# Transformer layer: two feed-forwards, two attention branches, merge, gated embedding

A Trainium2 kernel in raw Bass, and a series of changes to it. Each change is traced through the code, then its result is given.

The kernel runs one layer on 256 tokens as two tiles of 128. The sync engine streams weight blocks of two 128-row tiles into a ring of four raw slots; the scalar engine rounds each into w_hi, the vector engine subtracts to get w_lo, and the tensor engine adds three products per tile into PSUM, ordered by raw_full, hi_split, lo_split and multiplied. Activations are transposed through two turn banks and split in the same way, ordered by turned, turned_hi and turned_lo. gpsimd builds the masks, loads small operands and takes the roots for the norms, which sumsq_done, meansq_done and rstd_done order. The sync engine finally stores h to the output.

## The inputs

The reference program's inputs, by name, type and shape:

~~~text
x: float32 [1, 256, 2048]
p: float32 [1, 1, 256, 256]
ffn1_norm: float32 [1, 2048]
ffn1_w_gate: float32 [1, 2048, 5632]
ffn1_w_up: float32 [1, 2048, 5632]
ffn1_w_down: float32 [1, 5632, 2048]
mix_norm: float32 [1, 2048]
w_in: float32 [1, 2048, 6168]
fox_forget_bias: float32 [1, 8]
gla_gate_up: float32 [1, 16, 512]
gla_gate_bias: float32 [1, 512]
gla_head_norm: float32 [1, 256]
w_branch_fox: float32 [1, 1024, 2048]
w_branch_gla: float32 [1, 1024, 2048]
w_merge_gate: float32 [1, 2048, 4096]
b_merge_gate: float32 [1, 4096]
w_out: float32 [1, 2048, 2048]
ffn2_norm: float32 [1, 2048]
ffn2_w_gate: float32 [1, 2048, 5632]
ffn2_w_up: float32 [1, 2048, 5632]
ffn2_w_down: float32 [1, 5632, 2048]
ple_norm: float32 [1, 2048]
w_ple_proj: float32 [1, 256, 2048]
w_ple_gate: float32 [1, 2048, 2048]
final_norm: float32 [2048]
~~~

## The kernel

This version passes the check below. Parts that the changes do not touch are left out, as marked.

~~~python
from contextlib import ExitStack
import concourse.bass as bass
from concourse import mybir
P = 128
F32 = mybir.dt.float32
F32R = mybir.dt.float32r
ALU = mybir.AluOpType
ACT = mybir.ActivationFunctionType
AX_X = mybir.AxisListType.X
TOK = 256
TT = TOK // P
D = 2048
KD = D // P
FF = 5632
HALF_KT = (24, 20)
PLE = 256
HEADS = 8
DH = 128
GH = 4
DK = 128
DV = 256
RANK = 16
TAU = 16.0
CHUNK = 64
EPS = 1e-6
COLS = 512
BK = 2
RING = 4
NEG = -3.0e38
FQ, FK, FV, GQ, GK, GV, GR = 0, 8, 16, 24, 28, 32, 40
SLABS = 48
FLOG = 3 * HEADS * DH
GLA0 = FLOG + HEADS
GDOWN = GLA0 + 2 * GH * DK + 2 * GH * DV
THIN = HEADS + RANK
THIN_FOX = 32
PHASES = {
# ... lines 38 to 42 left out
PLE_GROUPS = (("E", 0, 0, "acc0"), ("E", 1, 1, "fox"), ("G", 0, 2, "acc2"), ("E", 2, 10, "fox"),
              ("G", 1, 11, "acc0"), ("E", 3, 19, "fox"), ("G", 2, 20, "acc2"), ("G", 3, 28, "acc0"))
TURNS = {"x": 8, "up1a": 12, "up1b": 10, "down1b": 8, "branch": 8, "out": 8,
# ... lines 46 to 57 left out
def build(nc, x, p, ffn1_norm, ffn1_w_gate, ffn1_w_up, ffn1_w_down, mix_norm, w_in,
# ... lines 59 to 61 left out
    BLOCK, GROUP, TURN, END = starts()
    x_tm = x[0].rearrange("(t p) d -> p t d", p=P)
    out_tm = out[0].rearrange("(t p) d -> p t d", p=P)
    with ExitStack() as ctx:
        def sb(name, shape, dt=F32):
            return ctx.enter_context(nc.sbuf_tensor(name, shape, dt))
        def shared(*views):
            size, made = 0, []
            for name, shape, dt in views:
                with nc.sbuf_tensor(name, shape, dt) as made_one:
# ... lines 72 to 78 left out
        def sem(name):
            return ctx.enter_context(nc.semaphore(name))
# ... lines 81 to 124 left out
        P_HI, P_LO = 2 * KD - 4, 2 * KD - 2
        acc = [ctx.enter_context(nc.psum_tensor(f"acc{i}", [P, COLS], F32)) for i in range(4)]
        turn_bank = [ctx.enter_context(nc.psum_tensor(f"turn{i}", [P, COLS], F32)) for i in range(2)]
        fox_bank = [ctx.enter_context(nc.psum_tensor(f"fox{i}", [P, COLS], F32)) for i in range(2)]
        raw_full = [sem(f"raw_full{i}") for i in range(RING)]
        hi_split = sem("hi_split")
        lo_split = sem("lo_split")
        multiplied = sem("multiplied")
        read_out = sem("read_out")
        turned = sem("turned")
        turned_hi = sem("turned_hi")
        turned_lo = sem("turned_lo")
        x_full = [sem(f"x_full{i}") for i in range(KD // BK)]
        first_gains_full, gains_full = sem("first_gains_full"), sem("gains_full")
        gains_turned, gains_ready = sem("gains_turned"), sem("gains_ready")
        ident_ready, consts = sem("ident_ready"), sem("consts")
        pool_chain = sem("pool_chain")
        silu_done = sem("silu_done")
        sumsq_done = sem("sumsq_done")
        meansq_done, rstd_done = sem("meansq_done"), sem("rstd_done")
# ... lines 145 to 157 left out
        gla_q_turned, gla_q_ready, gla_kv, gla_state = (sem(n) for n in ("gla_q_turned", "gla_q_ready", "gla_kv", "gla_state"))
        gla_read, gla_squares, gla_means, gla_rstds = (sem(n) for n in ("gla_read", "gla_squares", "gla_means", "gla_rstds"))
        gla_y, gla_y_turned, gla_y_hi, gla_y_lo = (sem(n) for n in ("gla_y", "gla_y_turned", "gla_y_hi", "gla_y_lo"))
        tail_full = sem("tail_full")
        embedded = sem("embedded")
        gained = sem("gained")
        out_ready_act, out_ready_dve, stored = sem("out_ready_act"), sem("out_ready_dve"), sem("stored")
        ple_banks = {"acc0": acc[0:2], "acc2": acc[2:4], "fox": fox_bank}
        def chunk_rows(c):
            return slice((c % 2) * CHUNK, (c % 2) * CHUNK + CHUNK), c // 2
        block = ctx.enter_context(nc.Block())
        @block.sync
        def _(sp):
            def slot_free(blk):
                sp.wait_ge(lo_split, blk - RING + 1)
            def load(blk, src):
                if blk >= RING:
                    slot_free(blk)
                sp.dma_start(raw[:, blk % RING, :, :], src.rearrange("(k p) c -> p k c", p=P))\
                  .then_inc(raw_full[blk % RING], 32)
            def load_pair(slot, j, w_gate, w_up, col):
                half = COLS // 2
                for w, at in ((w_gate, 0), (w_up, half)):
                    sp.dma_start(raw[:, slot, :, at:at + half],
                                 w[0, BK * P * j:BK * P * (j + 1), bass.ds(col, half)]
                                 .rearrange("(k p) c -> p k c", p=P)).then_inc(raw_full[slot], 16)
            def feed_forward(up, down, w_gate, w_up, w_down, kt0, kts):
                b, n = BLOCK[up], PHASES[up][0]
                first = 1 if b == 0 else 0
                if first:
                    for j in range(8):
                        piece = slice(BK * P * j, BK * P * (j + 1))
                        sp.dma_start(h[:, :, piece], x_tm[:, :, piece]).then_inc(x_full[j], 16)
                        if j >= RING:
                            slot_free(j)
                        load_pair(j % RING, j, w_gate, w_up, 0)
                with sp.Fori(first, n) as i:
                    for j in range(8):
                        slot_free(b + 8 * i + j)
                        load_pair(j % RING, j, w_gate, w_up, kt0 * P + i * (COLS // 2))
                b = BLOCK[down]
                for c in range(4):
                    for j in range(kts // BK):
                        r = (kt0 + BK * j) * P
                        load(b + c * (kts // BK) + j, w_down[0, r:r + BK * P, COLS * c:COLS * (c + 1)])
            def plain(blk, w, row, col):
                load(blk, w[0, row:row + BK * P, col:col + COLS])
            feed_forward("up1a", "down1a", ffn1_w_gate, ffn1_w_up, ffn1_w_down, 0, HALF_KT[0])
# ... lines 206 to 222 left out
            for kind, c, first, _ in PLE_GROUPS:
                if kind == "E":
                    plain(BLOCK["ple"] + first, w_ple_proj, 0, COLS * c)
                else:
                    for j in range(8):
                        plain(BLOCK["ple"] + first + j, w_ple_gate, BK * P * j, COLS * c)
            for n in range(2):
                for t, ready in ((1, out_ready_dve), (0, out_ready_act)):
                    sp.wait_ge(ready, n + 1)
                    at = n * (D // 2)
                    sp.dma_start(out_tm[:, t, at:at + D // 2], h[:, t, at:at + D // 2]).then_inc(stored, 16)
            sp.wait_ge(stored, 64)
        @block.gpsimd
        def _(pool):
            def select(ap, pattern, base, channel, fill, op=ALU.is_ge):
                nc.gpsimd.affine_select(out=ap, in_=ap, pattern=pattern, compare_op=op, fill=fill,
                                        base=base, channel_multiplier=channel).then_inc(pool_chain, 1)
            nc.gpsimd.memset(ident[:], 0.0).then_inc(pool_chain, 1)
            pool.wait_ge(pool_chain, 1)
            select(ident[:], [[-1, P]], 0, 1, 1.0, ALU.not_equal)
            pool.wait_ge(pool_chain, 2)
            nc.gpsimd.memset(meansq[:], 1.0).then_inc(ident_ready, 1)
            nc.gpsimd.memset(ones[:], 1.0).then_inc(pool_chain, 1)
            nc.gpsimd.memset(up_to[:], 1.0).then_inc(pool_chain, 1)
            nc.gpsimd.memset(later_in_chunk[:], 1.0).then_inc(pool_chain, 1)
            nc.gpsimd.memset(behind[:], 1.0).then_inc(pool_chain, 1)
            nc.gpsimd.memset(causal[:], 0.0).then_inc(pool_chain, 1)
            nc.gpsimd.memset(in_chunk[:], 1.0).then_inc(pool_chain, 1)
            nc.gpsimd.memset(down_t, 1.0).then_inc(pool_chain, 1)
            pool.wait_ge(pool_chain, 9)
            select(up_to[:], [[1, P]], 0, -1, 0.0)
            select(later_in_chunk[:], [[-1, P]], -1, 1, 0.0)
            select(behind[:], [[P, TT], [-1, TOK]], -1, 1, 0.0)
            select(causal[:, 0:P], [[-1, P]], 0, 1, NEG)
            select(causal[:, 2 * P:3 * P], [[-1, P]], 0, 1, NEG)
            select(in_chunk[:, 0:1], [[0, 1]], CHUNK - 1, -1, 0.0)
            select(in_chunk[:, 1:2], [[0, 1]], -CHUNK, 1, 0.0)
            pool.wait_ge(pool_chain, 16)
            nc.gpsimd.affine_select(out=later_in_chunk[:, 0:CHUNK], in_=later_in_chunk[:, 0:CHUNK], pattern=[[0, CHUNK]],
                                    compare_op=ALU.is_ge, fill=0.0, base=CHUNK - 1, channel_multiplier=-1).then_inc(consts, 1)
            nc.gpsimd.memset(y_r[:, 0:16, :].bitcast(F32), 0.0).then_inc(thin_zeroed, 1)
            pool.dma_start(forget_bias[:], fox_forget_bias[0:1, :].to_broadcast([P, HEADS])).then_inc(thin_full, 16)
            pool.dma_start(thin_raw[:, :, 0:HEADS],
                           w_in[0, :, FLOG:FLOG + HEADS].rearrange("(k p) c -> p k c", p=P)).then_inc(thin_full, 16)
            pool.dma_start(thin_raw[:, :, HEADS:THIN],
                           w_in[0, :, GDOWN:GDOWN + RANK].rearrange("(k p) c -> p k c", p=P)).then_inc(thin_full, 16)
            pool.dma_start(gate_up[0:RANK, :], gla_gate_up[0]).then_inc(thin_full, 16)
            pool.dma_start(gate_up[RANK:RANK + 1, :], gla_gate_bias[0:1, :]).then_inc(thin_full, 16)
            def root(n):
                pool.wait_ge(meansq_done, n + 1)
                nc.gpsimd.tensor_tensor(rstd[:], meansq[:], minus_half[:], ALU.pow).then_inc(rstd_done, 1)
            def load_bias(g):
                if g >= 2:
                    pool.wait_ge(read_out, GROUP["merge"] + g - 1)
                pool.dma_start(merge_bias[:, g % 2, :],
                               b_merge_gate[0:1, COLS * g:COLS * (g + 1)].to_broadcast([P, COLS]))\
                    .then_inc(bias_full[g % 2], 16)
            def mask_log_f(head):
                if head >= 2:
                    pool.wait_ge(fox_scored, head - 1)
                m = masked_log_f[:, head % 2, :, :]
                for n, (mask, t) in enumerate(((up_to, 0), (ones, 0), (up_to, 1))):
                    nc.gpsimd.tensor_scalar(m[:, n, :], mask[:], log_f[:, t, head:head + 1], None, ALU.mult)\
                        .then_inc(fox_masked, 1)
# ... lines 287 to 289 left out
            load_bias(1)
            pool.wait_ge(log_f_done, 1)
            mask_log_f(0)
            mask_log_f(1)
            for g in range(1, 8):
                if g % 2 == 0:
                    pool.wait_ge(gla_means, g // 2)
                    nc.gpsimd.tensor_tensor(gla_rstd[:], gla_meansq[:], minus_half[:], ALU.pow).then_inc(gla_rstds, 1)
                if g + 1 < 8:
                    load_bias(g + 1)
                    mask_log_f(g + 1)
            pool.wait_ge(gla_means, 4)
            nc.gpsimd.tensor_tensor(gla_rstd[:], gla_meansq[:], minus_half[:], ALU.pow).then_inc(gla_rstds, 1)
            root(2)
            pool.wait_ge(multiplied, BLOCK["down2b"])
            pool.dma_start(p_tm, p[0, 0].rearrange("(t p) c -> p t c", p=P)).then_inc(tail_full, 16)
            pool.dma_start(final_gain, final_norm.rearrange("(a d) -> a d", a=1).to_broadcast([P, D])).then_inc(tail_full, 16)
            root(3)
            root(4)
        @block.scalar
        def _(act):
            chain = [0]
            def after_own(ins):
                chain[0] += 1
                ins.then_inc(act_chain, 1)
                act.wait_ge(act_chain, chain[0])
            def split(blk, slot, full):
                act.wait_ge(raw_full[slot], 32 * full)
                if not isinstance(blk, int) or blk >= RING:
                    act.wait_ge(multiplied, blk - RING + 1)
                nc.scalar.activation(w_hi[:, slot, :, :], raw[:, slot, :, :], ACT.Copy).then_inc(hi_split, 1)
            def splits(blk, j0, j1, full=None):
                for j in range(j0, j1):
                    if full is None:
                        split(blk + j, (blk + j) % RING, (blk + j) // RING + 1)
                    else:
                        split(blk + j, j % RING, full + j // RING)
            def turn_gained(t, hi, kt, gain):
                act.wait_ge(turned, t + 1)
                for k in range(2):
                    last = nc.scalar.activation(hi[:, kt + k, :], turn_bank[t % 2][:, k * TOK:(k + 1) * TOK],
                                                ACT.Copy, scale=gains[:, gain + kt + k:gain + kt + k + 1])
                last.then_inc(turned_hi, 1)
            def turn_plain(t, bank, out_ap):
                act.wait_ge(turned, t + 1)
                nc.scalar.activation(out_ap, turn_bank[bank][:, :].rearrange("p (k c) -> p k c", k=2), ACT.Copy)\
                    .then_inc(turned_hi, 1)
            def square_tile(c, t):
                made = nc.scalar.activation(scratch[:, t, :], h[:, t, COLS * c:COLS * (c + 1)], ACT.Square,
                                            accum_out=sumsq[:, t, c:c + 1])
                if t == TT - 1:
                    made.then_inc(sumsq_done, 1)
            def square(c):
                for t in range(TT):
                    square_tile(c, t)
            def silu(g, first_bank, n):
                act.wait_ge(multiplied, g)
                for t in range(TT):
                    last = nc.scalar.activation(scratch[:, t, 0:TOK], acc[first_bank + t][:, 0:TOK], ACT.Silu,
                                                scale=rstd[:, t:t + 1])
                last.then_inc(silu_done, 1)
            def no_tail():
                pass
            def up_phase(name, norm, tail_out, tail_split):
# ... lines 354 to 358 left out
                splits(b, 6, 8)
                act.wait_ge(rstd_done, norm + 1)
                with act.Fori(0, n // 2 - 1) as i:
                    for s in range(2):
# ... lines 363 to 375 left out
            def turn_hidden(t, bank, group):
                turn_plain(t, bank, slab_r[:, bass.ds(BK * group, BK), :])
            def down_phase(up, down, kts, squares, hi=None, gain=None, turn_p=False):
                b, g, n, nb = BLOCK[down], GROUP[down], PHASES[up][0], kts // BK
                for c in range(4):
# ... lines 381 to 391 left out
                        turn_plain(TURN["p"], TURN["p"] % 2, y_r[:, P_HI:P_HI + 2, :])
            def turn_rows(name, c, hi, gain):
                act.wait_ge(read_out, GROUP[name] + c + 1)
                square(c)
                for k in range(2):
                    turn_gained(TURN[name] + 2 * c + k, hi, 4 * c + 2 * k, gain)
            act.dma_start(gains_rows[0:KD, :], ffn1_norm[0].rearrange("(k p) -> k p", p=P)).then_inc(first_gains_full, 16)
            act.dma_start(gains_rows[KD:2 * KD, :], mix_norm[0].rearrange("(k p) -> k p", p=P)).then_inc(gains_full, 16)
            act.dma_start(gains_rows[2 * KD:3 * KD, :], ffn2_norm[0].rearrange("(k p) -> k p", p=P)).then_inc(gains_full, 16)
            act.dma_start(gains_rows[3 * KD:4 * KD, :], ple_norm[0].rearrange("(k p) -> k p", p=P)).then_inc(gains_full, 16)
            act.dma_start(gains_rows[4 * KD:4 * KD + 2, :], gla_head_norm[0].rearrange("(k p) -> k p", p=P)).then_inc(gains_full, 16)
            act.wait_ge(ident_ready, 1)
            nc.scalar.activation(minus_half[:], meansq[:], ACT.Copy, scale=-0.5)
            b = BLOCK["up1a"]
            act.wait_ge(gains_ready, 1)
            turn_gained(0, x_hi, 0, 0)
            split(b, 0, 1)
            for j in range(1, 8):
                split(b + j, j % RING, j // RING + 1)
                turn_gained(j, x_hi, 2 * j, 0)
                for c, t in {2: [(0, 0)], 3: [(0, 1)], 4: [(1, 0)], 5: [(1, 1)], 6: [(2, 0), (2, 1)],
                             7: [(3, 0), (3, 1)]}.get(j, []):
                    if t == 0:
                        act.wait_ge(x_full[2 * c], 16)
                        act.wait_ge(x_full[2 * c + 1], 16)
                        if c > 0:
                            act.wait_ge(sumsq_done, c)
                    square_tile(c, t)
            n, t0 = PHASES["up1a"][0], TURN["up1a"]
            with act.Fori(0, n // 2 - 1) as i:
                for s in range(2):
                    start = b + 8 * (s + 1) + 16 * i
                    full = b // RING + 2 * (s + 1) + 4 * i + 1
                    splits(start, 0, 4, full)
                    act.wait_ge(rstd_done, 1)
                    silu(start, 2 * s, None)
                    splits(start, 4, 6, full)
                    turn_hidden(t0 + s + 2 * i, (t0 + s) % 2, s + 2 * i)
                    splits(start, 6, 8, full)
            start = b + 8 * (n - 1)
            splits(start, 0, 4)
# ... lines 433 to 439 left out
            b, g0 = BLOCK["project"], GROUP["project"]
            def project_out(after, bank, slab0, func=ACT.Copy):
                act.wait_ge(multiplied, after)
                for t in range(TT):
# ... lines 444 to 452 left out
            nc.scalar.activation(thin_hi[:, :, 0:RANK], thin_raw[:, :, HEADS:THIN], ACT.Copy)
            nc.scalar.activation(thin_hi[:, :, THIN_FOX:THIN_FOX + HEADS], thin_raw[:, :, 0:HEADS], ACT.Copy).then_inc(thin_hi_done, 1)
            act.wait_ge(rstd_done, 2)
            with act.Fori(0, 4) as i:
                for s in range(2):
# ... lines 458 to 492 left out
            def fox_qk_copy(head):
                act.wait_ge(fox_turned, head + 1)
                nc.scalar.activation(qk_t[:, 0:TOK], fox_bank[0][:, 0:TOK], ACT.Copy, scale=DH ** -0.5)
                nc.scalar.activation(qk_t[:, TOK:], fox_bank[0][:, TOK:], ACT.Copy).then_inc(fox_qk, 1)
            def fox_exponentials(head):
                act.wait_ge(fox_max, head + 1)
                for n, sl in enumerate((slice(0, P), slice(P, 3 * P))):
                    last = nc.scalar.activation(probs[:, sl], probs[:, sl], ACT.Exp, bias=neg_max[:, n:n + 1],
                                                accum_out=row_sum[:, n:n + 1])
                last.then_inc(fox_exp, 1)
            def fox_probs_copy(head):
                act.wait_ge(fox_probs_turned, head + 1)
                nc.scalar.activation(probs_t[:], fox_bank[0][:, 0:3 * P], ACT.Copy).then_inc(fox_probs_t, 1)
            def fox_result(head):
                act.wait_ge(fox_mixed, head + 1)
                nc.scalar.activation(slab_r[:, FQ + head, :], fox_bank[1][:, 0:TOK], ACT.Copy).then_inc(fox_y_hi, 1)
            def gla_queries(pair):
                act.wait_ge(gla_q_turned, pair + 1)
                nc.scalar.activation(gq_t[:], turn_bank[0][:, :].rearrange("p (h c) -> p h c", h=2), ACT.Copy,
                                     scale=DK ** -0.5).then_inc(gla_q_ready, 1)
            def gla_square(n):
                act.wait_ge(gla_read, 2 * n + 2)
                for hh in range(2):
                    last = nc.scalar.activation(scratch[:, hh, 0:DV], turn_bank[1][:, hh * DV:(hh + 1) * DV],
                                                ACT.Square, accum_out=gla_sumsq[:, hh:hh + 1])
                last.then_inc(gla_squares, 1)
# ... lines 519 to 549 left out
            def gate_sigmoid(n):
                nc.scalar.activation(gates[:, n, :, :], gates[:, n, :, :], ACT.Sigmoid).then_inc(sigmoid_done, 1)
            def turn_merged(c):
                for k in range(2):
                    t = TURN["branch"] + 2 * c + k
                    turn_plain(t, t % 2, x_hi[:, 4 * c + 2 * k:4 * c + 2 * k + 2, :])
# ... lines 556 to 593 left out
            def ple_gate(c):
                _, _, first, banks = next(x for x in PLE_GROUPS if x[:2] == ("G", c))
                if c > 0:
                    act.wait_ge(gained, TT * c)
                act.wait_ge(multiplied, BLOCK["ple"] + first + 8)
                for t in range(TT):
                    nc.scalar.activation(scratch[:, t, :], ple_banks[banks][t][:, :], ACT.Sigmoid,
                                         scale=rstd[:, t:t + 1]).then_inc(sigmoid_done, 1)
            def ple_embedding(c):
                _, _, first, banks = next(x for x in PLE_GROUPS if x[:2] == ("E", c))
                act.wait_ge(multiplied, BLOCK["ple"] + first + 1)
                for t in range(TT):
                    last = nc.scalar.activation(embedding[:, c, t, :], ple_banks[banks][t][:, :], ACT.Copy)
                last.then_inc(embedded, 1)
            def square_last(c):
                act.wait_ge(sumsq_done, 16 + c)
                for t in range(TT):
                    act.wait_ge(gained, 2 * c + t + 1)
                    last = nc.scalar.activation(turn_bank[t][:, :], h[:, t, COLS * c:COLS * (c + 1)], ACT.Square,
                                                accum_out=sumsq[:, t, c:c + 1])
                last.then_inc(sumsq_done, 1)
            b = BLOCK["ple"]
            splits(b, 0, 5)
# ... lines 617 to 620 left out
            splits(b, 6, 13)
            act.wait_ge(rstd_done, 4)
            ple_gate(0)
            splits(b, 13, 14)
# ... lines 625 to 632 left out
            square_last(1)
            splits(b, 25, 31)
            ple_gate(2)
            splits(b, 31, 33)
            square_last(2)
            splits(b, 33, 36)
            ple_gate(3)
            square_last(3)
            act.wait_ge(rstd_done, 5)
            for n in range(2):
                nc.scalar.activation(h[:, 0, D // 2 * n:D // 2 * (n + 1)].rearrange("p (c d) -> p c d", c=2),
                                     embedding[:, 2 * n:2 * n + 2, 0, :], ACT.Copy, scale=rstd[:, 0:1]).then_inc(out_ready_act, 1)
        @block.vector
        def _(dve):
            chain = [0]
            def after_own(ins):
                chain[0] += 1
                ins.then_inc(dve_chain, 1)
                dve.wait_ge(dve_chain, chain[0])
            def split(blk, slot):
                dve.wait_ge(hi_split, blk + 1)
                nc.vector.tensor_tensor(w_lo[:, slot, :, :], raw[:, slot, :, :], w_hi[:, slot, :, :].bitcast(F32),
                                        ALU.subtract).then_inc(lo_split, 1)
            def splits(blk, j0, j1, slot0=None):
                for j in range(j0, j1):
                    split(blk + j, (blk + j) % RING if slot0 is None else (slot0 + j) % RING)
            def turn_gained(t, hi, lo, kt, gain):
                dve.wait_ge(turned_hi, t + 1)
                for k in range(2):
                    last = nc.vector.scalar_tensor_tensor(
                        out=lo[:, kt + k, :], in0=turn_bank[t % 2][:, k * TOK:(k + 1) * TOK],
                        scalar=gains[:, gain + kt + k:gain + kt + k + 1], in1=hi[:, kt + k, :].bitcast(F32),
                        op0=ALU.mult, op1=ALU.subtract)
                last.then_inc(turned_lo, 1)
            def turn_plain(t, bank, hi_ap, lo_ap):
                dve.wait_ge(turned_hi, t + 1)
                nc.vector.tensor_tensor(lo_ap, turn_bank[bank][:, :].rearrange("p (k c) -> p k c", k=2),
                                        hi_ap.bitcast(F32), ALU.subtract).then_inc(turned_lo, 1)
            def mean_square(n):
                dve.wait_ge(sumsq_done, 4 * n + 4)
                after_own(nc.vector.tensor_reduce(meansq[:], sumsq[:], AX_X, ALU.add))
                nc.vector.tensor_scalar(meansq[:], meansq[:], 1.0 / D, EPS, ALU.mult, ALU.add).then_inc(meansq_done, 1)
            silus = [0]
            def hidden_out(silu_count, bank):
# ... lines 677 to 682 left out
            def turn_hidden(t, bank, group, kts):
                turn_plain(t, bank, slab_r[:, bass.ds(BK * group, BK), :], slab_r[:, bass.ds(kts + BK * group, BK), :])
            def up_groups(name, kts):
                b, n, t0, s0 = BLOCK[name], PHASES[name][0], TURN[name], silus[0]
                with dve.Fori(0, n // 2 - 1) as i:
                    for s in range(2):
                        start = b + 8 * (s + 1) + 16 * i
                        splits(start, 0, 4, 0)
                        hidden_out(s0 + s + 1 + 2 * i, 2 * s)
                        splits(start, 4, 6, 0)
                        turn_hidden(t0 + s + 2 * i, (t0 + s) % 2, s + 2 * i, kts)
                        splits(start, 6, 8, 0)
                start = b + 8 * (n - 1)
                splits(start, 0, 4)
                hidden_out(s0 + n - 1, 0)
                splits(start, 4, 6)
                turn_hidden(t0 + n - 2, (t0 + n) % 2, n - 2, kts)
                splits(start, 6, 8)
                silus[0] += n
# ... lines 702 to 708 left out
            def turn_rows(name, c, hi, lo, gain):
                for k in range(2):
                    turn_gained(TURN[name] + 2 * c + k, hi, lo, 4 * c + 2 * k, gain)
            def down_groups(up, down, kts, hi=None, lo=None, gain=None, turn_p=False):
                b, n, nb = BLOCK[down], PHASES[up][0], kts // BK
                for c in range(4):
                    start = b + nb * c
                    splits(start, 0, 4)
                    if c == 0:
                        hidden_out(silus[0], 2)
                    else:
                        rows_out(down, c - 1, start, 0.5)
                    splits(start, 4, 6)
                    if c == 0:
                        turn_hidden(TURN[up] + n - 1, (TURN[up] + n - 1) % 2, n - 1, kts)
                    elif gain is not None:
                        turn_rows(down, c - 1, hi, lo, gain)
                    splits(start, 6, nb)
                    if c == 0 and turn_p:
                        turn_plain(TURN["p"], TURN["p"] % 2, y_r[:, P_HI:P_HI + 2, :], y_r[:, P_LO:P_LO + 2, :])
            def second_part(up, down, before, hi, lo, gain, turn_p=False):
                b = BLOCK[up]
                splits(b, 0, 4)
                rows_out(before, 3, b, 0.5)
                splits(b, 4, 8)
                up_groups(up, HALF_KT[1])
                down_groups(up, down, HALF_KT[1], hi, lo, gain, turn_p)
            dve.wait_ge(gains_turned, 1)
            nc.vector.tensor_copy(gains[:, 0:KD], fox_bank[0][:, 0:KD]).then_inc(gains_ready, 1)
            dve.wait_ge(gains_ready, 1)
            b = BLOCK["up1a"]
            turn_gained(0, x_hi, x_lo, 0, 0)
            split(b, 0)
            for j in range(1, 8):
                split(b + j, j % RING)
                turn_gained(j, x_hi, x_lo, 2 * j, 0)
                if j == 4:
                    dve.wait_ge(gains_turned, 2)
                    nc.vector.tensor_copy(gains[:, KD:], fox_bank[1][:, KD:4 * KD + 2])
            mean_square(0)
            up_groups("up1a", HALF_KT[0])
            down_groups("up1a", "down1a", HALF_KT[0])
            second_part("up1b", "down1b", "down1a", x_hi, x_lo, KD)
            b = BLOCK["project"]
            splits(b, 0, 4)
            rows_out("down1b", 3, b, 0.5)
            splits(b, 4, 6)
# ... lines 756 to 767 left out
            dve.wait_ge(thin_turned, 1)
            dve.wait_ge(rstd_done, 2)
            for t in range(TT):
                last = nc.vector.tensor_scalar(thin_z[:, t, :], fox_bank[1][:, P * t:P * t + 2 * THIN_FOX], rstd[:, t:t + 1],
# ... lines 772 to 821 left out
            def fox_result(head):
                dve.wait_ge(fox_y_hi, head + 1)
                nc.vector.tensor_tensor(slab_r[:, FK + head, :], fox_bank[1][:, 0:TOK],
                                        slab_r[:, FQ + head, :].bitcast(F32), ALU.subtract).then_inc(fox_y_lo, 1)
# ... lines 826 to 838 left out
            def gla_mean(n):
                dve.wait_ge(gla_squares, n + 1)
                nc.vector.tensor_scalar(gla_meansq[:], gla_sumsq[:], 1.0 / DV, EPS, ALU.mult, ALU.add).then_inc(gla_means, 1)
# ... lines 842 to 895 left out
            def turn_merged(c):
                for k in range(2):
                    t, kt = TURN["branch"] + 2 * c + k, 4 * c + 2 * k
                    turn_plain(t, t % 2, x_hi[:, kt:kt + 2, :], x_lo[:, kt:kt + 2, :])
# ... lines 900 to 943 left out
            splits(b, 6, 8)
            dve.wait_ge(rstd_done, 3)
            up_groups("up2a", HALF_KT[0])
            down_groups("up2a", "down2a", HALF_KT[0])
            second_part("up2b", "down2b", "down2a", x_hi, x_lo, 3 * KD, True)
            def ple_out(c):
                dve.wait_ge(embedded, c + 1)
                columns = slice(COLS * c, COLS * (c + 1))
                for t in range(TT):
                    dve.wait_ge(sigmoid_done, 8 + TT * c + t + 1)
                    after_own(nc.vector.tensor_tensor(scratch[:, t, :], embedding[:, c, t, :], scratch[:, t, :], ALU.mult))
                    after_own(nc.vector.tensor_tensor(h[:, t, columns], h[:, t, columns], scratch[:, t, :], ALU.add))
                    nc.vector.tensor_tensor(embedding[:, c, t, :], h[:, t, columns], final_gain[:, columns], ALU.mult)\
                        .then_inc(gained, 1)
            b = BLOCK["ple"]
            splits(b, 0, 4)
# ... lines 960 to 965 left out
            ple_out(0)
            splits(b, 13, 22)
            ple_out(1)
            splits(b, 22, 31)
            ple_out(2)
            splits(b, 31, 36)
            ple_out(3)
            mean_square(4)
            dve.wait_ge(rstd_done, 5)
            for n in range(2):
                nc.vector.tensor_scalar(h[:, 1, D // 2 * n:D // 2 * (n + 1)].rearrange("p (c d) -> p c d", c=2),
                                        embedding[:, 2 * n:2 * n + 2, 1, :], rstd[:, 1:2], None, ALU.mult).then_inc(out_ready_dve, 1)
        @block.tensor
        def _(pe):
            def blocks(blk, bank, hi, lo, j0, j1, nb, slot0=None, tiles=None, banks=None):
                for j in range(j0, j1):
                    slot = (blk + j) % RING if slot0 is None else (slot0 + j) % RING
                    if tiles:
                        tiles(j)
                    pe.wait_ge(lo_split, blk + j + 1)
                    for k in range(BK):
                        kt = BK * j + k
                        for t in range(TT):
                            tok = slice(t * P, (t + 1) * P)
                            to = (banks or acc[bank:bank + TT])[t][:, :]
                            nc.tensor.matmul(to, hi(kt)[:, tok], w_hi[:, slot, k, :], start=kt == 0, stop=False)
                            nc.tensor.matmul(to, hi(kt)[:, tok], w_lo[:, slot, k, :], start=False, stop=False)
                            last = nc.tensor.matmul(to, lo(kt)[:, tok], w_hi[:, slot, k, :], start=False,
                                                    stop=kt == BK * nb - 1)
                    last.then_inc(multiplied, 1)
            def bank_free(group):
                pe.wait_ge(read_out, group - 1)
            def of(hi_tensor, lo_tensor, hi0=0, lo0=0):
                return (lambda kt: hi_tensor[:, hi0 + kt, :]), (lambda kt: lo_tensor[:, lo0 + kt, :])
            def turn(t, bank, tile):
                if not isinstance(t, int) or t >= 2:
                    pe.wait_ge(turned_lo, t - 1)
                for k in range(2):
                    for tok in range(TT):
                        at = k * TOK + tok * P
                        last = nc.tensor.transpose(turn_bank[bank][:, at:at + P], tile(k, tok), ident[:])
                last.then_inc(turned, 1)
            def turn_rows(name, c):
                pe.wait_ge(read_out, GROUP[name] + c + 1)
                for n in range(2):
                    t = TURN[name] + 2 * c + n
                    turn(t, t % 2, lambda k, tok: h[:, tok, (4 * c + 2 * n + k) * P:(4 * c + 2 * n + k + 1) * P])
            def turn_hidden(t, bank, group):
                pe.wait_ge(read_out, group)
                turn(t, bank, lambda k, tok: scratch[:, tok, TOK + k * P:TOK + (k + 1) * P])
            def tiles_of(first_turn):
                return lambda j: pe.wait_ge(turned_lo, first_turn + j + 1)
            def up_groups(name, hi, lo):
                b, n, t0, g = BLOCK[name], PHASES[name][0], TURN[name], GROUP[name]
                with pe.Fori(0, n // 2 - 1) as i:
                    for s in range(2):
                        start, group = b + 8 * (s + 1) + 16 * i, g + s + 1 + 2 * i
                        bank = 2 * ((s + 1) % 2)
                        bank_free(group)
                        blocks(start, bank, hi, lo, 0, 2, 8, 0)
                        turn_hidden(t0 + s + 2 * i, (t0 + s) % 2, group)
                        blocks(start, bank, hi, lo, 2, 8, 8, 0)
                start, group = b + 8 * (n - 1), g + n - 1
                bank_free(group)
                blocks(start, 2, hi, lo, 0, 2, 8)
                turn_hidden(t0 + n - 2, (t0 + n) % 2, group)
                blocks(start, 2, hi, lo, 2, 8, 8)
            def down_groups(up, down, kts, turns, turn_p=False):
                b, g, n, nb = BLOCK[down], GROUP[down], PHASES[up][0], kts // BK
                hi, lo = of(slab_r, slab_r, 0, kts)
                for c in range(4):
                    start, bank = b + nb * c, 2 * (c % 2)
                    bank_free(g + c)
                    tiles = tiles_of(TURN[up]) if c == 0 else None
                    blocks(start, bank, hi, lo, 0, 2, nb, tiles=tiles)
                    if c == 0:
                        turn_hidden(TURN[up] + n - 1, (TURN[up] + n - 1) % 2, g)
                    elif turns:
                        turn_rows(down, c - 1)
                    blocks(start, bank, hi, lo, 2, 6, nb, tiles=tiles)
                    if c == 0 and turn_p:
                        pe.wait_ge(tail_full, 32)
                        turn(TURN["p"], TURN["p"] % 2, lambda k, tok: p_tm[:, tok, k * P:(k + 1) * P])
                    blocks(start, bank, hi, lo, 6, nb, nb, tiles=tiles)
            pe.wait_ge(ident_ready, 1)
            pe.wait_ge(first_gains_full, 16)
            nc.tensor.transpose(fox_bank[0][:, 0:KD], gains_rows[0:KD, :], ident[0:KD, 0:KD]).then_inc(gains_turned, 1)
            def turn_x(n):
                pe.wait_ge(x_full[n], 16)
                turn(n, n % 2, lambda k, tok: h[:, tok, (2 * n + k) * P:(2 * n + k + 1) * P])
            x_of = of(x_hi, x_lo)
            turn_x(0)
            turn_x(1)
            for j in range(8):
                if j == 2:
                    pe.wait_ge(gains_full, 64)
                    nc.tensor.transpose(fox_bank[1][:, 0:4 * KD + 2], gains_rows[:], ident[0:4 * KD + 2, 0:4 * KD + 2])\
                        .then_inc(gains_turned, 1)
                blocks(0, 0, *x_of, j, j + 1, 8, tiles=tiles_of(0))
                if j + 2 < 8:
                    turn_x(j + 2)
            up_groups("up1a", *x_of)
            down_groups("up1a", "down1a", HALF_KT[0], False)
            bank_free(GROUP["up1b"])
# ... lines 1070 to 1117 left out
            blocks(start, 2, *x_of, 0, 2, 8)
            pe.wait_ge(consts, 1)
            pe.wait_ge(log_a_done, 1)
            for t in range(TT):
# ... lines 1122 to 1140 left out
            def fox_scores(head):
# ... lines 1142 to 1144 left out
                    pe.wait_ge(fox_y_lo, head)
                m = masked_log_f[:, head % 2, :, :]
                s0, s1 = fox_bank[1][:, 0:P], fox_bank[1][:, P:3 * P]
                nc.tensor.matmul(s0, qk_t[:, 0:P], qk_t[:, TOK:TOK + P], start=True, stop=False)
                nc.tensor.matmul(s0, m[:, 0, :], behind[:, 0, 0:P], start=False, stop=True)
                nc.tensor.matmul(s1, qk_t[:, P:TOK], qk_t[:, TOK:], start=True, stop=False)
                nc.tensor.matmul(fox_bank[1][:, P:2 * P], m[:, 1, :], behind[:, 0, 0:P], start=False, stop=False)
                nc.tensor.matmul(s1, m[:, 2, :], behind[:, 1, :], start=False, stop=True).then_inc(fox_scored, 1)
            def fox_turn_probs(head):
                pe.wait_ge(fox_probs, head + 1)
                for n in range(3):
                    last = nc.tensor.transpose(fox_bank[0][:, n * P:(n + 1) * P], probs[:, n * P:(n + 1) * P], ident[:])
                last.then_inc(fox_probs_turned, 1)
            def fox_mix(head):
# ... lines 1159 to 1161 left out
                nc.tensor.matmul(fox_bank[1][:, P:TOK], slab[:, FV + head, 1, :], probs_t[:, TOK:],
                                 start=False, stop=True, skip_group_check=True).then_inc(fox_mixed, 1)
            def gla_turn_queries(pair):
                if pair > 0:
# ... lines 1166 to 1226 left out
            def turn_merged(c):
                pe.wait_ge(read_out, g0 + 2 * c + 2)
                for n in range(2):
                    t = TURN["branch"] + 2 * c + n
                    turn(t, t % 2, lambda k, tok: gates[:, c, tok, (2 * n + k) * P:(2 * n + k + 1) * P])
# ... lines 1232 to 1268 left out
            for kind, c, first, banks in PLE_GROUPS:
                start, at = BLOCK["ple"] + first, ple_banks[banks]
                if kind == "E":
                    if c == 0:
                        pe.wait_ge(turned_lo, TURN["p"] + 1)
                        bank_free(GROUP["ple"])
                    elif c > 1:
# ... lines 1276 to 1278 left out
                        turn_rows("down2b", 3)
                else:
                    if c == 1:
                        pe.wait_ge(embedded, 1)
                    if c > 1:
                        pe.wait_ge(sigmoid_done, 8 + TT * (c - 1))
                    blocks(start, 0, *x_of, 0, 8, 8, tiles=tiles_of(TURN["down2b"]) if c == 0 else None, banks=at)
_INS = ["x", "p", "ffn1_norm", "ffn1_w_gate", "ffn1_w_up", "ffn1_w_down", "mix_norm", "w_in",
        "fox_forget_bias", "gla_gate_up", "gla_gate_bias", "gla_head_norm", "w_branch_fox",
        "w_branch_gla", "w_merge_gate", "b_merge_gate", "w_out", "ffn2_norm", "ffn2_w_gate",
        "ffn2_w_up", "ffn2_w_down", "ple_norm", "w_ple_proj", "w_ple_gate", "final_norm"]
def kernel(**inputs):
    import numpy as np
# ... lines 1292 to 1295 left out
    for name in _INS:
        a = np.ascontiguousarray(inputs[name])
        arrays[f"in_{name}"] = a
        args.append(nc.dram_tensor(f"in_{name}", a.shape, mybir.dt.from_np(a.dtype), kind="ExternalInput").ap())
    args.append(nc.dram_tensor("out_0", (1, TOK, D), F32, kind="ExternalOutput").ap())
# ... lines 1301 to 1304 left out
~~~

## The check

Each version is built for the chip and then run in the instruction-level simulator with its race detector on. The run must end, and the outputs must be finite and agree with the reference within bounds. A version can fail by a data race (a PSUM bank conflict among them), a semaphore race, a deadlock, NaN or inf, wrong values, a read of memory that it has not written, or a refusal by the build. The simulator fills memory that was never written with NaN and refuses most reads of bytes that still belong to an earlier tile.

## Change 1, to the kernel above

~~~diff
--- before.py
+++ after.py
@@ -734,7 +734,7 @@
                 up_groups(up, HALF_KT[1])
                 down_groups(up, down, HALF_KT[1], hi, lo, gain, turn_p)
             dve.wait_ge(gains_turned, 1)
-            nc.vector.tensor_copy(gains[:, 0:KD], fox_bank[0][:, 0:KD]).then_inc(gains_ready, 1)
+            nc.vector.tensor_copy(gains[:], fox_bank[0][:, 0:4 * KD + 2]).then_inc(gains_ready, 1)
             dve.wait_ge(gains_ready, 1)
             b = BLOCK["up1a"]
             turn_gained(0, x_hi, x_lo, 0, 0)
~~~

The first copy on the vector engine now moves the first 4 * KD + 2 columns of fox_bank[0] into gains, where it moved only the first KD columns. Two things are to be checked: whether every column of fox_bank[0] that the copy reads has been written by then, and whether gains[:, KD:] holds the values from fox_bank[1] before any turn_gained reads them.

The tensor engine's first instruction is `nc.tensor.transpose(fox_bank[0][:, 0:KD], gains_rows[0:KD, :], ident[0:KD, 0:KD])`, and its completion raises gains_turned to 1. KD is 2048 / 128 = 16, so it fills columns 0 to 15. `dve.wait_ge(gains_turned, 1)` waits for that transpose alone; the one that covers all of gains_rows comes at j == 2 and writes fox_bank[1]. The copy now reads 4 * KD + 2 = 66 columns of fox_bank[0], so columns 16 to 65 are read unwritten.

For gains[:, KD:], the copy under `if j == 4:` still waits for gains_turned 2 and takes `fox_bank[1][:, KD:4 * KD + 2]`. The opening turn_gained calls pass gain 0 and kt up to 14, so they read columns 0 to 15; gain KD is first passed by second_part, later in the vector engine's program. The stray values would be replaced before use, so a chip would not be harmed. The check still stops at the vector engine's first copy, on unwritten PSUM.

Verdict: it reads memory that it has not written, or goes out of bounds.

Result: the version read memory that it had not written, or went out of bounds.

~~~text
RuntimeError: Attempt to read data for psum tensor fox0 (id: 7) accessed memory that's partially uninitialized
~~~

## Change 2, to the kernel above

~~~diff
--- before.py
+++ after.py
@@ -405,25 +405,22 @@
             b = BLOCK["up1a"]
             act.wait_ge(gains_ready, 1)
             turn_gained(0, x_hi, 0, 0)
-            split(b, 0, 1)
-            for j in range(1, 8):
+            for j in range(8):
                 split(b + j, j % RING, j // RING + 1)
-                turn_gained(j, x_hi, 2 * j, 0)
-                for c, t in {2: [(0, 0)], 3: [(0, 1)], 4: [(1, 0)], 5: [(1, 1)], 6: [(2, 0), (2, 1)],
-                             7: [(3, 0), (3, 1)]}.get(j, []):
-                    if t == 0:
-                        act.wait_ge(x_full[2 * c], 16)
-                        act.wait_ge(x_full[2 * c + 1], 16)
-                        if c > 0:
-                            act.wait_ge(sumsq_done, c)
-                    square_tile(c, t)
+                if j < 7:
+                    turn_gained(j + 1, x_hi, 2 * (j + 1), 0)
+                if j >= 4:
+                    act.wait_ge(x_full[j - 4], 16)
+                    if j > 4:
+                        act.wait_ge(sumsq_done, j - 4)
+                    square(j - 4)
+            act.wait_ge(rstd_done, 1)
             n, t0 = PHASES["up1a"][0], TURN["up1a"]
             with act.Fori(0, n // 2 - 1) as i:
                 for s in range(2):
                     start = b + 8 * (s + 1) + 16 * i
                     full = b // RING + 2 * (s + 1) + 4 * i + 1
                     splits(start, 0, 4, full)
-                    act.wait_ge(rstd_done, 1)
                     silu(start, 2 * s, None)
                     splits(start, 4, 6, full)
                     turn_hidden(t0 + s + 2 * i, (t0 + s) % 2, s + 2 * i)
~~~

The scalar engine's opening loop now runs turn_gained one tile ahead, squares a whole column group from j = 4 on, and waits on rstd_done once before the Fori. Two things are to be checked: whether all COLS columns of h that square(j - 4) reads have landed by then, and whether the new order of split and turn_gained leaves no circular wait with blocks and turn_x.

Each x_full guards one piece of BK * P = 256 columns, while square(c) reads 512, pieces 2c and 2c + 1. `act.wait_ge(x_full[j - 4], 16)` names piece c only. By then the scalar engine has also passed turn_gained(j + 1), or turn 7 at j = 7, so turned has reached j + 2 or 8. The tensor engine issues turn_x in order, each behind its own x_full[n]. At j = 4 pieces 0 to 5 have landed and 0, 1 are read; at j = 5, 0 to 6 against 2, 3; at j = 6 and 7 all eight.

turn_gained(j + 1) needs turn_x(j + 1), which follows blocks j - 1 and so needs lo_split j and turned_lo j. The scalar engine has already issued split and turn_gained through j, so the vector engine can deliver both. split(b + j) needs multiplied j - 3, block j - 4, whose inputs are older still. Four squares raise sumsq_done to 4, mean_square(0) raises meansq_done, and root waits only for that, so the single rstd_done wait needs no later split.

Verdict: it passes the check.

Result: the version passed the check.

## Change 3, on top of change 2

~~~diff
--- before.py
+++ after.py
@@ -134,8 +134,8 @@
         turned = sem("turned")
         turned_hi = sem("turned_hi")
         turned_lo = sem("turned_lo")
-        x_full = [sem(f"x_full{i}") for i in range(KD // BK)]
-        first_gains_full, gains_full = sem("first_gains_full"), sem("gains_full")
+        x_full = [sem(f"x_full{i}") for i in range(4)]
+        gains_full = sem("gains_full")
         gains_turned, gains_ready = sem("gains_turned"), sem("gains_ready")
         ident_ready, consts = sem("ident_ready"), sem("consts")
         pool_chain = sem("pool_chain")
@@ -186,8 +186,8 @@
                 first = 1 if b == 0 else 0
                 if first:
                     for j in range(8):
-                        piece = slice(BK * P * j, BK * P * (j + 1))
-                        sp.dma_start(h[:, :, piece], x_tm[:, :, piece]).then_inc(x_full[j], 16)
+                        if j < 4:
+                            sp.dma_start(h[:, :, COLS * j:COLS * (j + 1)], x_tm[:, :, COLS * j:COLS * (j + 1)]).then_inc(x_full[j], 16)
                         if j >= RING:
                             slot_free(j)
                         load_pair(j % RING, j, w_gate, w_up, 0)
@@ -248,8 +248,9 @@
             nc.gpsimd.memset(behind[:], 1.0).then_inc(pool_chain, 1)
             nc.gpsimd.memset(causal[:], 0.0).then_inc(pool_chain, 1)
             nc.gpsimd.memset(in_chunk[:], 1.0).then_inc(pool_chain, 1)
+            nc.gpsimd.memset(minus_half[:], -0.5).then_inc(pool_chain, 1)
             nc.gpsimd.memset(down_t, 1.0).then_inc(pool_chain, 1)
-            pool.wait_ge(pool_chain, 9)
+            pool.wait_ge(pool_chain, 10)
             select(up_to[:], [[1, P]], 0, -1, 0.0)
             select(later_in_chunk[:], [[-1, P]], -1, 1, 0.0)
             select(behind[:], [[P, TT], [-1, TOK]], -1, 1, 0.0)
@@ -257,7 +258,7 @@
             select(causal[:, 2 * P:3 * P], [[-1, P]], 0, 1, NEG)
             select(in_chunk[:, 0:1], [[0, 1]], CHUNK - 1, -1, 0.0)
             select(in_chunk[:, 1:2], [[0, 1]], -CHUNK, 1, 0.0)
-            pool.wait_ge(pool_chain, 16)
+            pool.wait_ge(pool_chain, 17)
             nc.gpsimd.affine_select(out=later_in_chunk[:, 0:CHUNK], in_=later_in_chunk[:, 0:CHUNK], pattern=[[0, CHUNK]],
                                     compare_op=ALU.is_ge, fill=0.0, base=CHUNK - 1, channel_multiplier=-1).then_inc(consts, 1)
             nc.gpsimd.memset(y_r[:, 0:16, :].bitcast(F32), 0.0).then_inc(thin_zeroed, 1)
@@ -334,14 +335,11 @@
                 act.wait_ge(turned, t + 1)
                 nc.scalar.activation(out_ap, turn_bank[bank][:, :].rearrange("p (k c) -> p k c", k=2), ACT.Copy)\
                     .then_inc(turned_hi, 1)
-            def square_tile(c, t):
-                made = nc.scalar.activation(scratch[:, t, :], h[:, t, COLS * c:COLS * (c + 1)], ACT.Square,
-                                            accum_out=sumsq[:, t, c:c + 1])
-                if t == TT - 1:
-                    made.then_inc(sumsq_done, 1)
             def square(c):
                 for t in range(TT):
-                    square_tile(c, t)
+                    last = nc.scalar.activation(scratch[:, t, :], h[:, t, COLS * c:COLS * (c + 1)], ACT.Square,
+                                                accum_out=sumsq[:, t, c:c + 1])
+                last.then_inc(sumsq_done, 1)
             def silu(g, first_bank, n):
                 act.wait_ge(multiplied, g)
                 for t in range(TT):
@@ -395,13 +393,11 @@
                 square(c)
                 for k in range(2):
                     turn_gained(TURN[name] + 2 * c + k, hi, 4 * c + 2 * k, gain)
-            act.dma_start(gains_rows[0:KD, :], ffn1_norm[0].rearrange("(k p) -> k p", p=P)).then_inc(first_gains_full, 16)
+            act.dma_start(gains_rows[0:KD, :], ffn1_norm[0].rearrange("(k p) -> k p", p=P)).then_inc(gains_full, 16)
             act.dma_start(gains_rows[KD:2 * KD, :], mix_norm[0].rearrange("(k p) -> k p", p=P)).then_inc(gains_full, 16)
             act.dma_start(gains_rows[2 * KD:3 * KD, :], ffn2_norm[0].rearrange("(k p) -> k p", p=P)).then_inc(gains_full, 16)
             act.dma_start(gains_rows[3 * KD:4 * KD, :], ple_norm[0].rearrange("(k p) -> k p", p=P)).then_inc(gains_full, 16)
             act.dma_start(gains_rows[4 * KD:4 * KD + 2, :], gla_head_norm[0].rearrange("(k p) -> k p", p=P)).then_inc(gains_full, 16)
-            act.wait_ge(ident_ready, 1)
-            nc.scalar.activation(minus_half[:], meansq[:], ACT.Copy, scale=-0.5)
             b = BLOCK["up1a"]
             act.wait_ge(gains_ready, 1)
             turn_gained(0, x_hi, 0, 0)
@@ -731,18 +727,16 @@
                 up_groups(up, HALF_KT[1])
                 down_groups(up, down, HALF_KT[1], hi, lo, gain, turn_p)
             dve.wait_ge(gains_turned, 1)
-            nc.vector.tensor_copy(gains[:, 0:KD], fox_bank[0][:, 0:KD]).then_inc(gains_ready, 1)
+            nc.vector.tensor_copy(gains[:], fox_bank[0][:, 0:4 * KD + 2]).then_inc(gains_ready, 1)
             dve.wait_ge(gains_ready, 1)
             b = BLOCK["up1a"]
             turn_gained(0, x_hi, x_lo, 0, 0)
-            split(b, 0)
-            for j in range(1, 8):
+            for j in range(8):
                 split(b + j, j % RING)
-                turn_gained(j, x_hi, x_lo, 2 * j, 0)
-                if j == 4:
-                    dve.wait_ge(gains_turned, 2)
-                    nc.vector.tensor_copy(gains[:, KD:], fox_bank[1][:, KD:4 * KD + 2])
+                if j < 7:
+                    turn_gained(j + 1, x_hi, x_lo, 2 * (j + 1), 0)
             mean_square(0)
+            dve.wait_ge(rstd_done, 1)
             up_groups("up1a", HALF_KT[0])
             down_groups("up1a", "down1a", HALF_KT[0])
             second_part("up1b", "down1b", "down1a", x_hi, x_lo, KD)
@@ -1045,10 +1039,11 @@
                         turn(TURN["p"], TURN["p"] % 2, lambda k, tok: p_tm[:, tok, k * P:(k + 1) * P])
                     blocks(start, bank, hi, lo, 6, nb, nb, tiles=tiles)
             pe.wait_ge(ident_ready, 1)
-            pe.wait_ge(first_gains_full, 16)
-            nc.tensor.transpose(fox_bank[0][:, 0:KD], gains_rows[0:KD, :], ident[0:KD, 0:KD]).then_inc(gains_turned, 1)
+            pe.wait_ge(gains_full, 80)
+            nc.tensor.transpose(fox_bank[0][:, 0:4 * KD + 2], gains_rows[:], ident[0:4 * KD + 2, 0:4 * KD + 2])\
+                .then_inc(gains_turned, 1)
             def turn_x(n):
-                pe.wait_ge(x_full[n], 16)
+                pe.wait_ge(x_full[n // 2], 16)
                 turn(n, n % 2, lambda k, tok: h[:, tok, (2 * n + k) * P:(2 * n + k + 1) * P])
             x_of = of(x_hi, x_lo)
             turn_x(0)
~~~

x arrives in four transfers, minus_half becomes a gpsimd memset, all gains pass through fox_bank[0] in one transpose and copy, and the opening loops and waits are adapted. Two things are to be checked: whether the pool_chain counts cover minus_half and every mask before their readers, and whether gains_full and gains_turned order the whole of gains_rows, fox_bank[0] and gains.

The ident memset and select bring pool_chain to 2. Eight memsets, minus_half and down_t the last two, bring it to 10, and `pool.wait_ge(pool_chain, 10)` covers them all. Seven selects give 17, which is awaited before the affine_select that raises consts. gpsimd reads minus_half in root behind these waits, and the tensor engine reads masks behind `pe.wait_ge(consts, 1)`.

Five loads of gains_rows add 16 each, 80 in all, and fill 16 * 4 + 2 = 66 rows. `pe.wait_ge(gains_full, 80)` precedes the transpose into 66 columns of fox_bank[0]; gains_turned 1 precedes the copy of all 66 into gains; gains_ready 1 precedes turn_gained on both engines. The wait for 64 at j == 2 is already met, and the opening vector code takes nothing from its fox_bank[1] result.

Transfer j of x brings 512 columns. turn_x(n) reads 256 of them inside transfer n // 2, and square(j - 4) reads exactly transfer j - 4. The vector loop now takes split(j), then turn j + 1, the scalar engine's own order.

Verdict: it passes the check.

Result: the version passed the check.

## Change 4, on top of change 3

~~~diff
--- before.py
+++ after.py
@@ -258,7 +258,7 @@
             select(causal[:, 2 * P:3 * P], [[-1, P]], 0, 1, NEG)
             select(in_chunk[:, 0:1], [[0, 1]], CHUNK - 1, -1, 0.0)
             select(in_chunk[:, 1:2], [[0, 1]], -CHUNK, 1, 0.0)
-            pool.wait_ge(pool_chain, 17)
+            pool.wait_ge(pool_chain, 16)
             nc.gpsimd.affine_select(out=later_in_chunk[:, 0:CHUNK], in_=later_in_chunk[:, 0:CHUNK], pattern=[[0, CHUNK]],
                                     compare_op=ALU.is_ge, fill=0.0, base=CHUNK - 1, channel_multiplier=-1).then_inc(consts, 1)
             nc.gpsimd.memset(y_r[:, 0:16, :].bitcast(F32), 0.0).then_inc(thin_zeroed, 1)
@@ -1049,10 +1049,6 @@
             turn_x(0)
             turn_x(1)
             for j in range(8):
-                if j == 2:
-                    pe.wait_ge(gains_full, 64)
-                    nc.tensor.transpose(fox_bank[1][:, 0:4 * KD + 2], gains_rows[:], ident[0:4 * KD + 2, 0:4 * KD + 2])\
-                        .then_inc(gains_turned, 1)
                 blocks(0, 0, *x_of, j, j + 1, 8, tiles=tiles_of(0))
                 if j + 2 < 8:
                     turn_x(j + 2)
@@ -1140,7 +1136,7 @@
                 nc.tensor.matmul(s0, qk_t[:, 0:P], qk_t[:, TOK:TOK + P], start=True, stop=False)
                 nc.tensor.matmul(s0, m[:, 0, :], behind[:, 0, 0:P], start=False, stop=True)
                 nc.tensor.matmul(s1, qk_t[:, P:TOK], qk_t[:, TOK:], start=True, stop=False)
-                nc.tensor.matmul(fox_bank[1][:, P:2 * P], m[:, 1, :], behind[:, 0, 0:P], start=False, stop=False)
+                nc.tensor.matmul(s1, m[:, 1, :], behind[:, 0, :], start=False, stop=False)
                 nc.tensor.matmul(s1, m[:, 2, :], behind[:, 1, :], start=False, stop=True).then_inc(fox_scored, 1)
             def fox_turn_probs(head):
                 pe.wait_ge(fox_probs, head + 1)
~~~

The last pool_chain wait falls to 16, the transpose of gains_rows into fox_bank[1] goes, and the m[:, 1, :] matmul in fox_scores spans all of s1. Two things are to be checked: whether a count of 16 orders every mask write before the final affine_select and the readers behind consts, and whether behind[:, 0, :] contributes exactly zero to the added columns of s1.

The memsets bring pool_chain to 10. The selects then count up_to 11, later_in_chunk 12, behind 13, causal 14 and 15, in_chunk 16 and 17. The last affine_select touches `later_in_chunk[:, 0:CHUNK]`, written by memset 5 and select 12. By the Trainium skill's GPSIMD page each core finishes its share of one instruction before the next, and an instruction completes when all eight cores have, so increments arrive in order and 16 covers 12. Only select 17 can be open, on in_chunk, another buffer. consts is raised by a later instruction, so its readers find that select complete too.

behind keeps 1.0 where -1 + p + P * i - j is at least 0. For i = 0 and columns j from 128 to 255, p is at most 127, so the value is at most -2 and the fill 0.0 stands. The wider matmul adds m times zero to columns that the start=True matmul on s1 has already written.

With the fox_bank[1] transpose gone, gains_turned still reaches 1, the only value the vector engine awaits, and gains comes whole from fox_bank[0].

Verdict: it passes the check.

Result: the version passed the check.

## Change 5, on top of change 2

~~~diff
--- before.py
+++ after.py
@@ -400,8 +400,6 @@
             act.dma_start(gains_rows[2 * KD:3 * KD, :], ffn2_norm[0].rearrange("(k p) -> k p", p=P)).then_inc(gains_full, 16)
             act.dma_start(gains_rows[3 * KD:4 * KD, :], ple_norm[0].rearrange("(k p) -> k p", p=P)).then_inc(gains_full, 16)
             act.dma_start(gains_rows[4 * KD:4 * KD + 2, :], gla_head_norm[0].rearrange("(k p) -> k p", p=P)).then_inc(gains_full, 16)
-            act.wait_ge(ident_ready, 1)
-            nc.scalar.activation(minus_half[:], meansq[:], ACT.Copy, scale=-0.5)
             b = BLOCK["up1a"]
             act.wait_ge(gains_ready, 1)
             turn_gained(0, x_hi, 0, 0)
@@ -421,6 +419,7 @@
                     start = b + 8 * (s + 1) + 16 * i
                     full = b // RING + 2 * (s + 1) + 4 * i + 1
                     splits(start, 0, 4, full)
+                    act.wait_ge(rstd_done, 1)
                     silu(start, 2 * s, None)
                     splits(start, 4, 6, full)
                     turn_hidden(t0 + s + 2 * i, (t0 + s) % 2, s + 2 * i)
~~~

The scalar engine no longer waits on ident_ready or computes minus_half from meansq, and it waits on rstd_done again inside the Fori, before each silu. Two things are to be checked: whether minus_half is written before the pow instructions on gpsimd read it, and whether the rstd_done wait before each silu can always be met and orders its read of rstd.

In the version it starts from, `nc.scalar.activation(minus_half[:], meansq[:], ACT.Copy, scale=-0.5)` turned the 1.0 that gpsimd puts in meansq into the exponent -0.5. The diff takes that write out. The constant memsets on gpsimd fill ident, meansq, ones, up_to, later_in_chunk, behind, causal, in_chunk, down_t and part of y_r; minus_half is not in that list.

The reader comes soon. Four squares bring sumsq_done to 4, mean_square(0) writes meansq and raises meansq_done to 1, and root with n = 0 passes `pool.wait_ge(meansq_done, n + 1)`. Its tensor_tensor with ALU.pow takes its exponent from `minus_half[:]`, which holds nothing written. A chip would use whatever lay there and scale every row wrongly.

The wait inside the Fori is sound by itself: value 1 satisfies every trip once root has run, and it puts each silu's read of rstd behind that pow. The tensor engine keeps its own ident_ready wait. But the pow precedes the first silu, and the check stops at its read of minus_half.

Verdict: it reads memory that it has not written, or goes out of bounds.

Result: the version read memory that it had not written, or went out of bounds.

~~~text
RuntimeError: Attempt to read data for sbuf tensor minus_half (id: 28) accessed memory that's uninitialized
~~~

## Change 6, on top of change 3

~~~diff
--- before.py
+++ after.py
@@ -727,7 +727,7 @@
                 up_groups(up, HALF_KT[1])
                 down_groups(up, down, HALF_KT[1], hi, lo, gain, turn_p)
             dve.wait_ge(gains_turned, 1)
-            nc.vector.tensor_copy(gains[:], fox_bank[0][:, 0:4 * KD + 2]).then_inc(gains_ready, 1)
+            nc.vector.tensor_copy(gains[:, 0:KD], fox_bank[0][:, 0:KD]).then_inc(gains_ready, 1)
             dve.wait_ge(gains_ready, 1)
             b = BLOCK["up1a"]
             turn_gained(0, x_hi, x_lo, 0, 0)
~~~

The vector engine's copy out of fox_bank[0] now moves the first KD columns into gains, where it moved 4 * KD + 2. Two things are to be checked: whether gains_ready still orders the columns that the first turn_gained calls read, and whether gains[:, KD:] is written before later phases read it as their scale.

The tensor engine waits for gains_full 80, transposes all of gains_rows into 66 columns of fox_bank[0] and raises gains_turned to 1. The vector engine then copies columns 0 to 15 and raises gains_ready to 1, for which both it and the scalar engine wait. The opening turn_gained calls pass gain 0 with kt from 0 to 14 and k up to 1, so they read gains columns 0 to 15. Those are written and ordered.

Columns 16 to 65 got their values from this one copy in the version it starts from: its opening loop holds only split and turn_gained, and the transpose into fox_bank[1] at j == 2 is not copied onward. `second_part("up1b", "down1b", "down1a", x_hi, x_lo, KD)` passes gain KD to turn_rows. With c = 0 and k = 0, turn_gained uses gains[:, 16:17], as `scale=` on the scalar engine and then as `scalar=` on the vector engine, which waits for turned_hi. That column was never filled, so the first gained turn of down1b reads unwritten memory; on a chip mix_norm would be garbage.

Verdict: it reads memory that it has not written, or goes out of bounds.

Result: the version read memory that it had not written, or went out of bounds.

~~~text
RuntimeError: Attempt to read data for sbuf tensor gains (id: 27) accessed memory that's uninitialized
~~~
